# A change to a kernel

A Trainium2 kernel in Tile. Each change is traced through the code before it is run; then its result is given, and at the end why.

## The inputs

From the reference program:

~~~python
D_MODEL = 1024
BATCH = 1
SEQ = 256
DEPTH = 2
DEC_BATCH = 8
DEC_SEQ = 8
PAST_LEN = 1024
PAGE_SIZE = 128
MIX_W = D_MODEL
SSD_W = MIX_W // 2
SSD_HD = 64
SSD_H = SSD_W // SSD_HD
SSD_N = 128
SSD_G = 2
SSD_CONV = 4
SSD_CHUNK = 128
SSD_CONV_DIM = SSD_W + 2 * SSD_G * SSD_N
POOL_W = MIX_W // 4
POOL_WINDOWS = (2, 4, 8, 16)
POOL_GC = POOL_W // len(POOL_WINDOWS)
POOL_KEEP = max(POOL_WINDOWS) - 1
NSA_W = MIX_W // 4
NSA_HD = 64
NSA_H = NSA_W // NSA_HD
CMP_STRIDE = 16
CMP_LEN = 2 * CMP_STRIDE
CMP_HID = 2 * NSA_HD
SLC_BLOCK = 64
N_SELECT = 16
WINDOW = 512
Q_BLOCK = 128
ROPE_DIM = NSA_HD // 4
ROPE_THETA = 500000.0
D_FF = 4 * D_MODEL
FFN_CONV = 3
RMS_EPS = 1e-6
OFF_Z = SSD_W
OFF_XBC = OFF_Z + SSD_CONV_DIM
OFF_DT = OFF_XBC + SSD_H
OFF_POOL = OFF_DT + POOL_W
OFF_Q = OFF_POOL + NSA_W
OFF_KV = OFF_Q + 6 * NSA_HD
IN_W = OFF_KV + 3 * NSA_H
IN_SPLITS = (OFF_Z, OFF_XBC, OFF_DT, OFF_POOL, OFF_Q, OFF_KV)
kernel_name = 'hymba_ssd_pool_nsa_decode_step'
~~~

## The kernel

This version passes the check below. Parts that the changes do not touch are left out, as marked.

~~~python
import numpy as np
D, T, L = 1024, 320, 2
TOK = [(0, 128), (128, 128), (256, 64)]
NEG = -1.0e30
EPS = 1e-6
_o = 0
for _n, _w in (("ID", 128), ("ONE", 128), ("TRI", 128), ("TRIU", 128), ("TRIS", 64), ("TRIUS", 64), ("GM", 128), ("SEL", 256), ("REP", 192),
               ("CAU", 128), ("CMP", 32), ("HS", 12), ("NEW", 8), ("WOLD", 8), ("COS", 24), ("SIN", 24), ("RW", 2),
               ("IC", 32), ("J1", 14), ("BM", 4)):
    globals()["C_" + _n] = _o
    _o += _w
NCST = _o
# ... lines 13 to 29 left out
    same = q[:, None] // 8 == q[None] // 8
# ... lines 31 to 41 left out
    for qt in range(2):
# ... lines 43 to 61 left out
def prep(a):
    cc = np.ascontiguousarray
    A = {}
# ... lines 65 to 67 left out
    vec, wg, wd, wna, wnb, w1, w2, pw = [], [], [], [], [], [], [], []
    for l in range(L):
# ... lines 70 to 101 left out
        pk = lambda w, k: np.asarray(w).reshape(16, 2, 64, k).transpose(1, 2, 0, 3).reshape(128, 16 * k)
# ... lines 103 to 107 left out
        w2.append(np.concatenate([np.asarray(a['nsa_w2_k'][l]), np.asarray(a['nsa_w2_v'][l]),
                                  pk(a['nsa_pe_k'][l], 1), pk(a['nsa_pe_v'][l], 1), bd.reshape(128, 256)], 1))
    A["wd"] = cc(np.stack(wd))
    A["vec"], A["wg"], A["wna"], A["wnb"] = cc(np.stack(vec)), cc(np.stack(wg)), cc(np.stack(wna)), cc(np.stack(wnb))
    A["w1"], A["w2"] = cc(np.stack(w1)), cc(np.stack(w2))
    c = np.asarray(a['cache_nsa_kv'])
    A["ccmp"] = cc(c.reshape(L, 80, 64, 2, 4, 64)[:, :, :, :, :2].transpose(0, 1, 3, 5, 2, 4).reshape(L, 80, 128, 128))
    ks = c[:, :, :, 2].reshape(L, 80, 2, 64, 64).transpose(0, 1, 2, 4, 3).reshape(L, 80, 128, 64)
    A["cslc"] = cc(np.concatenate([ks, c[:, :, :, 3]], 3))
    A["pt"] = cc(np.asarray(a['page_table']).reshape(1, 64))
    w = np.asarray(a['state_nsa_win'])
# ... lines 119 to 125 stand in the diff
    A["s_ssm"] = cc(np.asarray(a['state_ssm']).transpose(0, 4, 1, 2, 3).reshape(L, 128, 8, 512))
    return A
def post(o):
    cc = np.ascontiguousarray
    y = o["o_y"].transpose(2, 1, 0).reshape(T, D)
    rows = o["o_rows"]
    rp = rows[:, :, :2].transpose(0, 2, 1, 3).reshape(L, 256, 6, 64)
# ... lines 133 to 137 left out
    return (cc(y[None, :256]), cc(y[256:].reshape(8, 8, D)), cc(rp[:, None, :, :4]), cc(rs[:, :, :, :4]),
            cc(rp[:, None, :, 4:]), cc(wins), cc(cv[:, None, :3]), cc(cv[:, 3:].reshape(L, 8, 3, 1024)),
            cc(o["o_ssp"].reshape(L, 128, 8, 64).transpose(0, 2, 3, 1)[:, None]),
            cc(o["o_sss"].reshape(L, 128, 8, 8, 64).transpose(0, 2, 3, 4, 1)),
            cc(po[:, None, :15]), cc(po[:, 15:].reshape(L, 8, 15, 256)),
            cc(ff[:, None, :2]), cc(ff[:, 2:].reshape(L, 8, 2, 4096)))
def build(ctx, tc, nc, A):
    from types import SimpleNamespace
    import concourse.bass as bass
    from concourse import mybir
    F32, F32R, I32 = mybir.dt.float32, mybir.dt.float32r, mybir.dt.int32
    AF, OP = mybir.ActivationFunctionType, mybir.AluOpType
    X, XY = mybir.AxisListType.X, mybir.AxisListType.XY
    PE, DVE, ACT, POOL, SP = nc.tensor, nc.vector, nc.scalar, nc.gpsimd, nc.sync
    def pool(n, b, **k):
# ... lines 153 to 170 stand in the diff
    sd = pool("sd", 3, space=bass.MemoryType.PSUM)
    def n2(shape, name):
        return n2_p.tile(shape, F32, name=name, tag="n2")
    def d2(name):
        return d2_p.tile([128, 512], F32, name=name, tag="d2")
    def tmp(name):
        return tmp_p.tile([128, 455], F32, name=name, tag="tmp")
    def pairs(name, n=2):
        ts = [A_p.tile([128, 2, T], F32, name=name, tag="A") for _ in range(n)]
        return ts, [ts[i // 2][:, i % 2] for i in range(2 * n)]
    def n1(name):
# ... lines 182 to 187 stand in the diff
        return sd.tile([128, 512], F32, name=name, tag="sd")
    xd = dram.tile([128, 8, T], F32, name="xd")
    def load_x(src):
        ts, x = pairs("x", 4)
        for i in range(4):
            SP.dma_start(ts[i], src[:, 2 * i:2 * i + 2])
        return x
    x = load_x(A["xT"])
    cst = one.tile([128, NCST], F32, name="cst")
    pt = one.tile([1, 64], I32, name="pt")
    ident = cst[:, C_ID:C_ID + 128]
    ones = cst[:, C_ONE:C_ONE + 128]
    def mm(out, l, r, start=True, stop=True):
        return PE.matmul(out, l, r, start=start, stop=stop, skip_group_check=True)
    def transpose(out, in_):
        k = in_.shape[0]
        return PE.transpose(out, in_, ident[:k, :k])
    def tt(eng, out, a, b, op):
        return eng.tensor_tensor(out, a, b, op)
    def samp(ap, w, o, n):
        return ap.rearrange("p (b w) -> p b w", w=w)[:, :, o:o + n]
    def b8(ap):
        return ap.rearrange("p (b q) -> p b q", q=8)
    def hp(a):
        return a.rearrange("p (h d) -> p h d", h=8)
    def rms(S, width):
        ps = sdt("ss")
        for j, (t0, n) in enumerate(TOK):
            mm(ps[:n, j:j + 1], S[:, t0:t0 + n], ones[:, 0:1])
        v = s2.tile([128, 3], F32, name="ms", tag="ms")
# ... lines 218 to 223 left out
        for _ in range(3):
            tt(DVE, t, y, y, OP.mult)
            DVE.scalar_tensor_tensor(t, t, -0.5, v, op0=OP.mult, op1=OP.mult)
            DVE.scalar_tensor_tensor(y, t, 1.5, y, op0=OP.add, op1=OP.mult)
        pb = sdt("rb")
        for j, (t0, n) in enumerate(TOK):
            dg = tmp("dg")[:, :128]
            DVE.tensor_scalar(dg[:n, :n], ident[:n, :n], y[:n, j:j + 1], None, op0=OP.mult)
            mm(pb[:, t0:t0 + n], ones[:n, :], dg[:n, :n])
        rb = s2.tile([128, T], F32, name="rb", tag="rb")
        ACT.activation(rb, pb[:, :T], AF.Copy)
        return y, rb
    def split_into(h, lo, src):
        ACT.activation(h, src, AF.Copy)
        tt(DVE, lo, src, h.bitcast(F32), OP.subtract)
# ... lines 239 to 246 stand in the diff
        ps = (big, sd, ns)[slot].tile([128, 512], F32, name="mt", tag=("big", "sd", "ns")[slot])
        h, lo = hl
        n = len(xh)
        for k in range(n):
            s = slice(step * k + off, step * k + off + 128)
            mm(ps[:, :T], h[:, s], xh[k], start=k == 0, stop=False)
            mm(ps[:, :T], h[:, s], xl[k], start=False, stop=False)
            mm(ps[:, :T], lo[:, s], xh[k], start=False, stop=k == n - 1)
        return ps
    def sq_acc(S, src, first, eng):
        if first:
            ACT.activation(S, src, AF.Square)
        else:
            q = tmp("sq")[:, :T]
            ACT.activation(q, src, AF.Square)
            tt(eng, S, S, q, OP.add)
    def prenorm(x, wcol, vec, upd):
        xh = xn_p.tile([128, 8, T], F32R, name="xh", tag="xh")
        xl = xn_p.tile([128, 8, T], F32R, name="xl", tag="xl")
        S = s2.tile([128, T], F32, name="S", tag="S")
        for k in range(8):
# ... lines 268 to 270 left out
            ACT.activation(xh[:, k], x[k], AF.Identity, scale=w)
# ... lines 272 to 274 left out
    def updater(mixo, w, rb):
        def f(x, k):
            t = tmp("xt")[:, :T]
            DVE.scalar_tensor_tensor(t, mixo[k], w(k), rb, op0=OP.mult, op1=OP.mult)
# ... lines 279 to 285 stand in the diff
                SP.dma_start(t[:, i], A[src][l, bass.ds(r, 1)].rearrange("o p c -> (o p) c"))
        return t
    def params(l):
        c = SimpleNamespace(l=l)
        c.vec = s2.tile([128, NV], F32, name="vec", tag="vec")
        SP.dma_start(c.vec, A["vec"][l])
        c.V = lambda i: c.vec[:, i:i + 1]
# ... lines 293 to 303 stand in the diff
            pss = [nst("nat") for _ in TOK]
            for k in range(8):
                if k % 2 == 0:
                    hh, ll = wsplit(A[src][l][:, k:k + 2].rearrange("p k c -> p (k c)"), 2 * width)
                s = slice((k % 2) * width, (k % 2) * width + width)
                for (t0, n), ps in zip(TOK, pss):
                    mm(ps[:n, :width], c.xh[k][:, t0:t0 + n], hh[:, s], start=k == 0, stop=False)
                    mm(ps[:n, :width], c.xl[k][:, t0:t0 + n], hh[:, s], start=False, stop=False)
# ... lines 312 to 329 stand in the diff
        tt(DVE, x1, t3, t2, OP.subtract)
        tt(DVE, t3, x2, cb, OP.mult)
        tt(DVE, x2, t3, t1, OP.add)
    def gates_dt(c):
        c.gt = gt = s1.tile([128, 3, 12], F32, name="gt", tag="gt")
        ACT.activation(gt, c.gd[:, :, 0:12], AF.Exp, scale=-1.0)
        DVE.tensor_scalar(gt, gt, 1.0, None, op0=OP.add)
        DVE.reciprocal(gt, gt)
        sh = [128, 3, 8]
        xd, e_, dn, s_, q_, dt, an = [s1.tile(sh, F32, name=n, tag=n) for n in ("xd", "e_", "dn", "s_", "q_", "dt", "an")]
        tt(DVE, xd, c.gd[:, :, 12:20], c.vec[:, None, V_DTB:V_DTB + 8].to_broadcast(sh), OP.add)
        DVE.tensor_scalar(e_, xd, -1.0, None, op0=OP.mult)
        tt(DVE, e_, xd, e_, OP.min)
        ACT.activation(e_, e_, AF.Exp)
        DVE.tensor_scalar(dn, e_, 2.0, None, op0=OP.add)
# ... lines 345 to 348 left out
        for i in (15, 13, 11, 9, 7, 5, 3):
            DVE.scalar_tensor_tensor(dn, dn, 1.0 / i, q_, op0=OP.add, op1=OP.mult)
        DVE.scalar_tensor_tensor(dn, dn, 1.0, s_, op0=OP.add, op1=OP.mult)
        DVE.tensor_scalar(xd, xd, 0.0, None, op0=OP.max)
        DVE.scalar_tensor_tensor(dt, dn, 2.0, xd, op0=OP.mult, op1=OP.add)
        ea = s1.tile([128, 8], F32, name="ea", tag="ea")
        ACT.activation(ea, c.vec[:, V_AL:V_AL + 8], AF.Exp)
        DVE.scalar_tensor_tensor(an, dt, -1.0, ea[:, None, :].to_broadcast(sh), op0=OP.mult, op1=OP.mult)
        c.dt, c.an = dt, an
    def xbc(c):
# ... lines 359 to 367 stand in the diff
            es = ext[:, 259:347]
            POOL.memset(ext[:, 0:3], 0.0)
            POOL.tensor_copy(samp(es, 11, 0, 3), scv[:, m])
            tt(DVE, ext[:, 3:259], ps[:, 0:256], c.rb[:, 0:256], OP.mult)
            tt(DVE, samp(es, 11, 3, 8), b8(ps[:, 256:T]), b8(c.rb[:, 256:T]), OP.mult)
            POOL.tensor_copy(ocv[:, m, 0:3], ext[:, 256:259])
            POOL.tensor_copy(ocv[:, m, 3:27].rearrange("p (b k) -> p b k", k=3), samp(es, 11, 8, 3))
            cv = tmp("cv")
            DVE.tensor_scalar(cv[:, 0:344], ext[:, 0:344], V(V_CW + 4 * m), None, op0=OP.mult)
            for k in range(1, 4):
                DVE.scalar_tensor_tensor(cv[:, 0:344], ext[:, k:k + 344], V(V_CW + 4 * m + k), cv[:, 0:344],
                                         op0=OP.mult, op1=OP.add)
            dst = c.xsT[m] if m < 4 else c.BC[m - 4]
            ACT.activation(dst[:, 0:256], cv[:, 0:256], AF.Silu, bias=V(V_CB + m))
            ACT.activation(b8(dst[:, 256:T]), samp(cv[:, 259:347], 11, 0, 8), AF.Silu, bias=V(V_CB + m))
        SP.dma_start(A["o_conv"][l], ocv)
    def zgate(c):
        _, c.sz = pairs("sz")
        for m in range(4):
            ps = mtile(wsplit(A["wg"][c.l, 4 + m // 2, m % 2]), c.xh, c.xl)
            tt(DVE, c.sz[m], ps[:, :T], c.rb, OP.mult)
# ... lines 389 to 397 stand in the diff
        for m in range(2):
            ps = mtile(wsplit(A["wg"][l, 6, m]), c.xh, c.xl)
            pex, ua, ub, pld = tmp("pex"), tmp("ua"), tmp("ub"), tmp("pld")
            es = pex[:, 271:455]
            POOL.memset(pex[:, 0:15], 0.0)
            POOL.tensor_copy(samp(es, 23, 0, 15), spl[:, m])
            tt(DVE, pex[:, 15:271], ps[:, 0:256], c.rb[:, 0:256], OP.mult)
            tt(DVE, samp(es, 23, 15, 8), b8(ps[:, 256:T]), b8(c.rb[:, 256:T]), OP.mult)
            POOL.tensor_copy(opl[:, m, 0:15], pex[:, 256:271])
            POOL.tensor_copy(opl[:, m, 15:135].rearrange("p (b k) -> p b k", k=15), samp(es, 23, 8, 15))
            tt(POOL, ua[:, 1:455], pex[:, 1:455], pex[:, 0:454], OP.add)
            if m == 0:
                tt(POOL, ub[hi_, 3:455], ua[hi_, 3:455], ua[hi_, 1:453], OP.add)
# ... lines 411 to 432 left out
    def ssd(c):
        l, V, an, dt, xsT, BC = c.l, c.V, c.an, c.dt, c.xsT, c.BC
        ps = sdt("ac")
# ... lines 436 to 445 left out
        for i, (t0, n, tri, triu) in enumerate(CH):
# ... lines 447 to 450 left out
            for hh in range(2):
                pa = sdt("abc")
# ... lines 453 to 511 left out
            else:
# ... lines 513 to 516 left out
                for q in range(2):
# ... lines 518 to 552 left out
                    sl = slice(256 + 32 * q, 288 + 32 * q)
# ... lines 554 to 560 left out
                    for m in range(4):
                        tt(POOL, xsT[m][:, sl], xsT[m][:, sl], yof[:, m], OP.add)
    def ssd_norm(c):
        ys = c.xsT
        S = s2.tile([128, T], F32, name="S", tag="S")
# ... lines 566 to 568 left out
        _, rs = rms(S, 512)
        for m in range(4):
            DVE.scalar_tensor_tensor(ys[m], ys[m], c.V(V_SN + m), rs, op0=OP.mult, op1=OP.mult)
            split_into(c.mh[:, m], c.ml[:, m], ys[m])
# ... lines 573 to 605 stand in the diff
            for kv in range(2):
                ps = nst("cs")
                pv = ps[:, 0:126].rearrange("p (b c) -> p b c", b=2)
                for kk in range(16):
                    hi, k8 = kk // 8, kk % 8
# ... lines 611 to 618 stand in the diff
            ACT.activation(c.cvb[g][:, b0:b0 + 2].rearrange("p b c -> p (b c)"), ps[:80, 0:128], AF.Copy)
    def nsa_prep(c):
        l, kvn, qn = c.l, c.kvn, c.qn
        pcl = n2([128, 2, 8, 16], "pcl")
        c.KT = KT = s1.tile([64, 528], F32, name="KT", tag="KT")
        c.qT = [n2([64, 4, 128], "qT") for _ in range(2)]
        kvd = n2([128, 2, 2, 2, 64], "kvd")
# ... lines 626 to 632 stand in the diff
                transpose(ps[:, 128 * i:128 * i + 128], kvd[:, j, i].rearrange("p u d -> p (u d)"))
            transpose(ps[:64, 256:384], kvn[:, j, 128:192])
            transpose(ps[:64, 384:512], kvn[:, j, 256:320])
            for i in range(2):
                for par in range(2):
                    r = slice(64 * par, 64 * par + 64)
                    v = ps[r, 128 * i:128 * i + 128].rearrange("p (c k u) -> p k c u", k=8, u=2)[:, :, :, par]
                    if par:
                        ACT.activation(pcl[r, i, :, 8 * j:8 * j + 8], v, AF.Copy)
                    else:
                        DVE.tensor_copy(pcl[r, i, :, 8 * j:8 * j + 8], v)
# ... lines 644 to 650 stand in the diff
        for kv in range(2):
            ps = nst("pc")
            for kk in range(16):
                hi, k8 = kk // 8, kk % 8
                mm(ps[:, 0:15], c.w1[kv][:, kk], pcl[:, kv, k8, hi:hi + 15], start=kk == 0, stop=kk == 15)
            ACT.activation(hc[:, kv, 0:15], ps[:, 0:15], AF.Gelu_apprx_tanh, bias=c.hb[:, kv:kv + 1])
        ps = nst("ckp")
        mm(ps[:64, 0:16], c.w2[:, 0:64], hc[:, 0, 0:16])
        DVE.tensor_copy(KT[:, 256:272], ps[:64, 0:16])
        ps = nst("cvp")
        hpd = n1("hpd").rearrange("p (h k) -> p h k", h=4)
        POOL.tensor_copy(hpd, hc[:, 1:2, :].to_broadcast([128, 4, 32]))
        mm(ps[:, 0:64], hpd.rearrange("p h k -> p (h k)"), c.w2[:, 64:128])
        c.cvd = s1.tile([128, 4, 64], F32, name="cvd", tag="cvd")
        POOL.memset(c.cvd, 0.0)
        for h in range(4):
            r = slice(32 * h, 32 * h + 32)
            DVE.tensor_copy(c.cvd[r, h], ps[r, 0:64])
        c.qsT = s1.tile([128, 8, 4, 8], F32, name="qsT", tag="qsT")
        ps = nst("qsT")
        for h in range(4):
# ... lines 672 to 719 stand in the diff
        DVE.tensor_scalar(sx, sx, 1e-30, None, op0=OP.max)
        DVE.reciprocal(sx, sx)
# ... lines 722 to 730 stand in the diff
        DVE.tensor_copy(pct, ps[:, 0:128])
        with tc.manual_schedule(engines={PE.engine}):
            pO = nst("O")
            for m in range(2):
                mm(pO[:, 128 * m:128 * m + 128], c.cvd[:, 2 * m:2 * m + 2].rearrange("p h d -> p (h d)"), pct,
                   start=m == 0, stop=False)
# ... lines 737 to 743 stand in the diff
                    ACT.activation(PT[:, :256 * nb], ps[:, :256 * nb], AF.Copy)
                else:
                    DVE.tensor_copy(PT[:, :256 * nb], ps[:, :256 * nb])
                r = 64 * (h % 2)
                for i in range(2 * nb):
                    o = 192 if i % 2 == 0 else 320
# ... lines 750 to 772 stand in the diff
        POOL.memset(Ps[:, 1095:1096], 0.0)
        ACT.activation(Ps[:, 1032:1095], pC[:, 264:327], AF.Exp, bias=nm[:, 0:1], accum_out=sx[:, 0:1])
        DVE.reciprocal(sx[:, 0:1], sx[:, 0:1])
        imp = s2.tile([128, 14], F32, name="imp", tag="imp")
        DVE.tensor_reduce(imp, Ps[:, 1036:1092].rearrange("p (j k) -> p j k", k=4), X, OP.add)
        tt(DVE, imp, imp, Ps[:, 1035:1088:4], OP.add)
        DVE.tensor_scalar(imp, imp, sx[:, 0:1], None, op0=OP.mult)
        pi = nst("imp")
        mm(pi[:, 0:14], cst[:, C_GM:C_GM + 128], imp)
        mn = s2.tile([128, 2], F32, name="mn", tag="mn")
        sj = s2.tile([128, 16], F32, name="sj", tag="sj")
        POOL.memset(sj, 0.0)
        DVE.tensor_reduce(mn[:, 0:1], pi[:, 0:14], X, OP.min)
        DVE.scalar_tensor_tensor(imp, pi[:, 0:14], mn[:, 0:1], cst[:, C_J1:C_J1 + 14], op0=OP.is_le, op1=OP.mult)
# ... lines 787 to 795 stand in the diff
        for b in B:
            mm(pB[o[b]].rearrange("p (a t) -> p a t", a=8), qsT[64:128, 4 * g + b], sl[b][64:128, :, 0:64])
        tt(DVE, Ps[:, 1024:1032], pC[:, 256:264], cst[:, C_NEW:C_NEW + 8], OP.add)
        for hf, p_ in ((0, pA), (1, pB)):
            tt(DVE, Ps[:, 0:1024].rearrange("p (a h t) -> p a h t", a=8, h=2)[:, :, hf],
               p_.rearrange("p (a t) -> p a t", a=8), sj[:, hf:16:2, None].to_broadcast([128, 8, 64]), OP.add)
        pg = nst("gs")
        mm(pg[:, 0:12], cst[:64, C_SEL + 128 * g:C_SEL + 128 * g + 128], c.gt[:64, 2])
        gs = s1.tile([128, 12], F32, name="gs", tag="gs")
        gr = s1.tile([128, 3], F32, name="gr", tag="gr")
        tt(DVE, gs, pg[:, 0:12], cst[:, C_HS:C_HS + 12], OP.mult)
        DVE.tensor_reduce(gr, gs.rearrange("p (h c) -> p c h", c=3), X, OP.add)
        parts = ((0, 1032, 1096), (2, 1096, 1616), (1, 0, 1032))
        for i, a, b in parts:
            if i:
                DVE.tensor_reduce(nm[:, i:i + 1], Ps[:, a:b], X, OP.max, negate=True)
                ACT.activation(Ps[:, a:b], Ps[:, a:b], AF.Exp, bias=nm[:, i:i + 1], accum_out=sx[:, i:i + 1])
# ... lines 813 to 819 stand in the diff
            ps = nst("pTs")
            PT = n2([128, 4, 128], "PT")
            cnt = min(4, 13 - i0)
            rows = 128 if i0 < 12 else 80
            for i in range(cnt):
                transpose(ps[:rows, 128 * i:128 * i + 128], srcs[i0 + i])
            v = ps[:rows, 0:128 * cnt].rearrange("p (i r) -> p i r", r=128)
            if i0 % 8:
                ACT.activation(PT[:rows, 0:cnt], v, AF.Copy)
            else:
# ... lines 830 to 843 stand in the diff
        t0 = 256 + 32 * g
        for hf in range(2):
            r = slice(64 * hf, 64 * hf + 64)
            DVE.tensor_copy(c.nT[r, :, t0:t0 + 32].rearrange("p m (b q) -> p m b q", q=8),
                            ps[r, 0:128].rearrange("p (b h q) -> p h b q", b=4, h=4)[:, hf::2])
    def out_proj(c):
        mhk, mlk = [c.mh[:, k] for k in KO], [c.ml[:, k] for k in KO]
        _, mixo = pairs("mixo", 4)
        S = s2.tile([128, T], F32, name="S", tag="S")
        for m in range(8):
            ps = mtile(wsplit(A["wg"][c.l, 7 + m // 2, m % 2]), mhk, mlk)
            ACT.activation(mixo[m], ps[:, :T], AF.Copy)
            sq_acc(S, ps[:, :T], m == 0, DVE)
        _, rb = rms(S, D)
        return updater(mixo, lambda k: c.V(V_MPOST + k), rb)
    def ffn(c, x, upd):
        l, V = c.l, c.V
        xh, xl, S = prenorm(x, V_FPRE, c.vec, upd)
        _, rb = rms(S, D)
        _, fo = pairs("fo", 4)
        acts = []
        def gate_val(m, sff, off):
# ... lines 866 to 887 left out
            acts.append((hl[:, 0], hl[:, 1]))
        S2 = s2.tile([128, T], F32, name="S", tag="S")
        def down(q):
            ks = acts[4 * q:4 * q + 4]
            for mg in range(4):
                hl = wsplit(A["wd"][l, 4 * q + mg])
                for m in (2 * mg, 2 * mg + 1):
                    ps = mtile(hl, [a[0] for a in ks], [a[1] for a in ks], 256, 128 * (m % 2), ROT[m])
                    if q == 0:
                        ACT.activation(fo[m], ps[:, :T], AF.Copy)
                    else:
                        tt(DVE, fo[m], fo[m], ps[:, :T], OP.add)
                    if q == 7:
                        sq_acc(S2, fo[m], m == 0, DVE)
# ... lines 902 to 910 stand in the diff
                    SP.dma_start(A["o_ffn"][l][:, 4 * q - 4:4 * q + 4], off)
            if q:
                down(q - 1)
        _, rb = rms(S2, D)
# ... lines 915 to 919 left out
    for l in range(L):
        c.xh, c.xl, S = prenorm(x, V_MPRE, c.vec, upd)
        if l == 0:
            SP.dma_start(cst, A["cst"])
        else:
# ... lines 925 to 946 stand in the diff
        c.mh = xn_p.tile([128, 8, T], F32R, name="mh", tag="xh")
        c.ml = xn_p.tile([128, 8, T], F32R, name="ml", tag="xl")
        pool_out(c)
        for m in range(2):
            split_into(c.mh[:, 6 + m], c.ml[:, 6 + m], c.nT[:, m])
        ssd_norm(c)
        SP.dma_start(A["o_winold"][l], A["wnat"][l][:, 8:512])
        upd = out_proj(c)
        x = load_x(xd if l else A["xT"])
# ... lines 956 to 961 stand in the diff
            compress(n, (2, 3))
            c = n
    for k in range(8):
        upd(x, k)
        SP.dma_start(A["o_y"][:, k], x[k])
# ... lines 967 to 974 left out
    A = {n: nc.dram_tensor(n, v.shape, mybir.dt.from_np(v.dtype), kind="ExternalInput").ap() for n, v in arrays.items()}
# ... lines 976 to 981 left out
~~~

## The check

Each version is built for the chip and then run in the instruction-level simulator with its race detector on. The run must end, and the outputs must be finite and agree with the reference within bounds. A version can fail by a data race, a semaphore race, a deadlock, NaN or inf, wrong values, a read of memory that it has not written, or a refusal by the build. The simulator fills memory that was never written with NaN and refuses most reads of bytes that still belong to an earlier tile. Tile gives a tile its slot at its first write; tiles of one tag take their slots in the order in which the code first writes them, while other ready work may be reordered; a deadlock over slots is found when the kernel is built.

## Change 1, to the kernel above

~~~diff
--- before.py
+++ after.py
@@ -119,7 +119,7 @@
     A["wnat"] = cc(w.reshape(L, 8, 512, 128))
     wk = w[:, :, :, 0].reshape(L, 8, 2, 256, 64).transpose(0, 2, 4, 1, 3).reshape(L, 128, 8, 256)
     wv = w[:, :, :, 1].reshape(L, 8, 4, 128, 64).transpose(0, 3, 1, 2, 4).reshape(L, 128, 8, 256)
-    A["wst"] = cc(np.stack([wk, wv], 3))
+    A["wst"] = cc(np.stack([wk, wv], 1))
     A["s_conv"] = cc(np.asarray(a['state_ssd_conv']).reshape(L, 8, 3, 8, 128).transpose(0, 4, 3, 1, 2))
     A["s_pool"] = cc(np.asarray(a['state_pool']).reshape(L, 8, 15, 2, 128).transpose(0, 4, 3, 1, 2))
     A["s_ffn"] = cc(np.asarray(a['state_ffn_conv']).reshape(L, 8, 2, 32, 128).transpose(0, 4, 3, 1, 2))
@@ -153,18 +153,20 @@
         return ctx.enter_context(tc.tile_pool(name=n, bufs=b, **k))
     one = pool("one", 1)
     raw_p = pool("raw", 3)
-    whl = pool("whl", 3)
+    wh_p = pool("wh", 3)
+    wl_p = pool("wl", 2)
     xn_p = pool("xn", 1)
-    c8_p = pool("c8", 3)
-    w8_p = pool("w8", 2)
+    w8_p = pool("w8", 6)
     A_p = pool("A", 14)
-    n2_p = pool("n2", 7)
+    n2_p = pool("n2", 4)
+    wv_p = pool("wv", 1)
     n1_p = pool("n1", 3)
     d2_p = pool("d2", 4)
     d1_p = pool("d1", 4)
     tmp_p = pool("tmp", 6)
     s1 = pool("s1", 1)
     s2 = pool("s2", 2)
+    io_p = pool("io", 3)
     dram = pool("dram", 1, space=bass.MemoryType.DRAM)
     big = pool("big", 2, space=bass.MemoryType.PSUM)
     ns = pool("ns", 3, space=bass.MemoryType.PSUM)
@@ -182,6 +184,8 @@
         return n1_p.tile([128, 128], F32, name=name, tag="n1")
     def d1(name, dt=F32):
         return d1_p.tile([128, 256], dt, name=name, tag="d1")
+    def io(name, n):
+        return io_p.tile([128, 270], F32, name=name, tag="io")[:, :n]
     def nst(name):
         return ns.tile([128, 512], F32, name=name, tag="ns")
     def sdt(name):
@@ -239,8 +243,8 @@
     def wsplit(src, width=1024):
         w = raw_p.tile([128, 1024], F32, name="raw", tag="raw")
         SP.dma_start(w[:, :width], src)
-        h = whl.tile([128, 1024], F32R, name="wh", tag="wh")
-        lo = whl.tile([128, 1024], F32R, name="wl", tag="wl", bufs=2)
+        h = wh_p.tile([128, 1024], F32R, name="wh", tag="wh")
+        lo = wl_p.tile([128, 1024], F32R, name="wl", tag="wl")
         split_into(h[:, :width], lo[:, :width], w[:, :width])
         return h, lo
     def mtile(hl, xh, xl, step=128, off=0, slot=0):
@@ -279,7 +283,7 @@
             tt(POOL if k % 2 else DVE, x[k], x[k], t, OP.add)
         return f
     def gather(l, src, g):
-        t = c8_p.tile([128, 16, 128], F32, name="cache", tag="c8")
+        t = w8_p.tile([128, 16, 128], F32, name="cache", tag="w8")
         with tc.manual_schedule(engines={SP.engine}):
             for i in range(16):
                 r = SP.value_load(pt[0:1, 16 * g + i:16 * g + i + 1], min_val=0, max_val=79)
@@ -293,11 +297,12 @@
         return c
     def natural(c):
         l = c.l
-        c.qn = s1.tile([128, 3, 256], F32, name="qn", tag="qn")
+        c.q2 = [A_p.tile([128, j, 256], F32, name="qn", tag="A") for j in (2, 1)]
+        c.qn = [c.q2[0][:, 0], c.q2[0][:, 1], c.q2[1][:, 0]]
         c.gd = s1.tile([128, 3, 20], F32, name="gd", tag="gd")
         c.kvn = s1.tile([128, 3, 384], F32, name="kvn", tag="kvn")
-        for t_ in (c.qn, c.gd, c.kvn):
-            POOL.memset(t_[64:128, 2], 0.0)
+        for t_ in (c.qn[2], c.gd[:, 2], c.kvn[:, 2]):
+            POOL.memset(t_[64:128], 0.0)
         rn8 = s1.tile([128, 3], F32, name="rn8", tag="rn8")
         DVE.tensor_scalar(rn8, c.rn, 0.125, None, op0=OP.mult)
         for src, width in (("wna", 276), ("wnb", 384)):
@@ -312,18 +317,18 @@
                     mm(ps[:n, :width], c.xh[k][:, t0:t0 + n], ll[:, s], start=False, stop=k == 7)
             for j, ((t0, n), ps) in enumerate(zip(TOK, pss)):
                 if src == "wna":
-                    ACT.activation(c.qn[:n, j], ps[:n, :256], AF.Copy, scale=rn8[:n, j:j + 1])
+                    ACT.activation(c.qn[j][:n], ps[:n, :256], AF.Copy, scale=rn8[:n, j:j + 1])
                     DVE.tensor_scalar(c.gd[:n, j], ps[:n, 256:276], c.rn[:n, j:j + 1], None, op0=OP.mult)
                 else:
                     ACT.activation(c.kvn[:n, j], ps[:n, :384], AF.Copy, scale=c.rn[:n, j:j + 1])
-    def rope(t, heads, stride, tag):
-        co = cst[:, C_COS:C_COS + 24].rearrange("p (j d) -> p j d", j=3)
-        si = cst[:, C_SIN:C_SIN + 24].rearrange("p (j d) -> p j d", j=3)
+    def rope(t, j0, nj, heads, stride):
+        co = cst[:, C_COS + 8 * j0:C_COS + 8 * (j0 + nj)].rearrange("p (j d) -> p j d", j=nj)
+        si = cst[:, C_SIN + 8 * j0:C_SIN + 8 * (j0 + nj)].rearrange("p (j d) -> p j d", j=nj)
         v = t.rearrange("p j (h s) -> p j h s", s=stride)
         x1, x2 = v[:, :, :, 0:8], v[:, :, :, 8:16]
-        sh = [128, 3, heads, 8]
+        sh = [128, nj, heads, 8]
         cb, sb = co[:, :, None, :].to_broadcast(sh), si[:, :, None, :].to_broadcast(sh)
-        t1, t2, t3 = [s1.tile(sh, F32, name="rp", tag=f"rp{i}{tag}") for i in range(3)]
+        t1, t2, t3 = [tmp("rp")[:, :8 * nj * heads].rearrange("p (j h s) -> p j h s", j=nj, h=heads) for i in range(3)]
         tt(DVE, t1, x1, sb, OP.mult)
         tt(DVE, t2, x2, sb, OP.mult)
         tt(DVE, t3, x1, cb, OP.mult)
@@ -359,9 +364,9 @@
         l, V = c.l, c.V
         _, c.xsT = pairs("xsT")
         _, c.BC = pairs("BC")
-        scv = s1.tile([128, 8, 8, 3], F32, name="scv", tag="scv")
+        scv = io("scv", 192).rearrange("p (m b k) -> p m b k", m=8, b=8)
         SP.dma_start(scv, A["s_conv"][l])
-        ocv = s1.tile([128, 8, 27], F32, name="ocv", tag="ocv")
+        ocv = io("ocv", 216).rearrange("p (m k) -> p m k", m=8)
         for m in range(8):
             ps = mtile(wsplit(A["wg"][l, m // 2, m % 2]), c.xh, c.xl)
             ext = tmp("ext")
@@ -389,9 +394,9 @@
             ACT.activation(c.sz[m], c.sz[m], AF.Silu)
     def pooling(c):
         l = c.l
-        spl = s1.tile([128, 2, 8, 15], F32, name="spl", tag="spl")
+        spl = io("spl", 240).rearrange("p (m b k) -> p m b k", m=2, b=8)
         SP.dma_start(spl, A["s_pool"][l])
-        opl = s1.tile([128, 2, 135], F32, name="opl", tag="opl")
+        opl = io("opl", 270).rearrange("p (m k) -> p m k", m=2)
         ic = cst[:, C_IC:C_IC + 32].rearrange("p (m t) -> p m t", m=2)
         lo_, hi_ = slice(0, 64), slice(64, 128)
         c.pld = []
@@ -573,33 +578,27 @@
     def load_w1(c):
         c.w2 = s1.tile([128, 416], F32, name="w2", tag="w2")
         SP.dma_start(c.w2, A["w2"][c.l])
+        ck = s1.tile([128, 4, 80], F32, name="ckT", tag="ckT")
+        c.ckT = [ck[0:64], ck[64:128]]
+        c.cvb = [s1.tile([80, 4, 64], F32, name="cvb", tag=f"cvb{g}") for g in range(2)]
         c.w1 = []
         for kv in range(2):
             w = w8_p.tile([128, 16, 128], F32, name="w1", tag="w8")
             SP.dma_start(w, A["w1"][c.l, kv].rearrange("p (k c) -> p k c", k=16))
             c.w1.append(w)
+    def enc_bias(c):
         c.hb = s1.tile([128, 2], F32, name="hb", tag="hb")
+        ps = nst("hb")
         for kv in range(2):
-            acc = n1("pa")
             for kk in range(16):
-                s = c.w2[:, 128 + 16 * kv + kk:129 + 16 * kv + kk]
-                if kk == 0:
-                    POOL.tensor_scalar(acc, c.w1[kv][:, kk], s, None, op0=OP.mult)
-                else:
-                    t = n1("pat")
-                    POOL.tensor_scalar(t, c.w1[kv][:, kk], s, None, op0=OP.mult)
-                    tt(POOL, acc, acc, t, OP.add)
-            ps = nst("hb")
-            mm(ps[:, 0:1], acc, ones[:, 0:1])
-            DVE.tensor_copy(c.hb[:, kv:kv + 1], ps[:, 0:1])
-    def compress(c, units):
+                o = 128 + 16 * kv + kk
+                mm(ps[:, kv:kv + 1], c.w1[kv][:, kk], c.w2[:, o:o + 1], start=kk == 0, stop=kk == 15)
+        DVE.tensor_copy(c.hb, ps[:, 0:2])
+    def compress(c, units, chs=None):
         l = c.l
-        if not hasattr(c, "ckT"):
-            c.ckT = [s1.tile([64, 4, 80], F32, name="ckT", tag=f"ckT{g}") for g in range(2)]
-            c.cvb = [s1.tile([80, 4, 64], F32, name="cvb", tag=f"cvb{g}") for g in range(2)]
         for gg in units:
             g, b0 = gg // 2, 2 * (gg % 2)
-            ch = gather(l, "ccmp", gg)
+            ch = chs.pop(0) if chs else gather(l, "ccmp", gg)
             chv = ch.rearrange("p a c -> p (a c)").rearrange("p (b c s) -> p b c s", b=2, s=16)
             hT = n2([128, 512], "hT")[:, :320].rearrange("p (v b c) -> p v b c", v=2, b=2)
             POOL.memset(hT, 0.0)
@@ -611,8 +610,9 @@
                     mm(pv, c.w1[kv][:, kk], chv[:, :, hi:hi + 63, 2 * k8 + kv], start=kk == 0, stop=kk == 15)
                 ACT.activation(hT[:, kv, :, 8:71], pv, AF.Gelu_apprx_tanh, bias=c.hb[:, kv:kv + 1])
             ps = nst("cks")
-            mm(ps[:64, 0:160], c.w2[:, 0:64], hT[:, 0].rearrange("p b c -> p (b c)"))
-            ACT.activation(c.ckT[g][:, b0:b0 + 2].rearrange("p b c -> p (b c)"), ps[:64, 0:160], AF.Copy)
+            r = slice(64 * g, 64 * g + 64)
+            mm(ps[r, 0:160], c.w2[:, 0:64], hT[:, 0].rearrange("p b c -> p (b c)"))
+            ACT.activation(c.ckT[g][:, b0:b0 + 2].rearrange("p b c -> p (b c)"), ps[r, 0:160], AF.Copy)
             ps = nst("cvs")
             for b in range(2):
                 mm(ps[:80, 64 * b:64 * b + 64], hT[:, 1, b], c.w2[:, 64:128])
@@ -626,7 +626,7 @@
         qd = n2([64, 4, 2, 64], "qd")
         for u in range(2):
             POOL.tensor_copy(kvd[:, :, :, u], kvn[:, 0:2, 0:128].rearrange("p j (i d) -> p j i d", i=2))
-            POOL.tensor_copy(qd[:, :, u], qn[:64, 2].rearrange("p (h d) -> p h d", h=4))
+            POOL.tensor_copy(qd[:, :, u], qn[2][:64].rearrange("p (h d) -> p h d", h=4))
         for j in range(2):
             ps = nst("kT")
             for i in range(2):
@@ -644,7 +644,7 @@
             ACT.activation(KT[:, 272 * j:272 * j + 256], ps[:64, 256:512], AF.Copy)
             ps = nst("qT")
             for h in range(4):
-                transpose(ps[:64, 128 * h:128 * h + 128], qn[:, j, 64 * h:64 * h + 64])
+                transpose(ps[:64, 128 * h:128 * h + 128], qn[j][:, 64 * h:64 * h + 64])
             ACT.activation(c.qT[j], ps[:64].rearrange("p (h t) -> p h t", h=4), AF.Copy)
         hc = n1("hc")[:, :64].rearrange("p (v k) -> p v k", v=2)
         POOL.memset(hc, 0.0)
@@ -672,48 +672,53 @@
             transpose(ps[:, 64 * h:64 * h + 64], qd[:, h].rearrange("p u d -> p (u d)"))
         ACT.activation(c.qsT.rearrange("p b h q -> p h b q"),
                        ps[:, 0:256].rearrange("p (h b q) -> p h b q", h=4, b=8), AF.Copy)
+        c.nT = A_p.tile([128, 2, T], F32, name="nT", tag="A")
+    def new_rows(c):
+        kvn = c.kvn
         pk = nst("kn")
-        transpose(pk[:64, 0:64], kvn[:64, 2, 128:192])
-        transpose(pk[:64, 64:128], kvn[:64, 2, 256:320])
         for g in range(2):
             for i, o in ((0, 0), (1, 72)):
-                DVE.tensor_copy(c.ckT[g][:, :, o:o + 8], b8(pk[:64, 64 * i + 32 * g:64 * i + 32 * g + 32]))
+                k0 = 128 + 128 * i - 64 * g
+                transpose(pk[:, 128 * g + 64 * i:128 * g + 64 * i + 64], kvn[:64, 2, k0:k0 + 128])
+                DVE.tensor_copy(c.ckT[g][:, :, o:o + 8],
+                                b8(pk[64 * g:64 * g + 64, 128 * g + 64 * i + 32 * g:128 * g + 64 * i + 32 * g + 32]))
             for b in range(4):
                 r0 = 32 * g + 8 * b
                 for o, k in ((0, 192), (72, 320)):
                     SP.dma_start(c.cvb[g][o:o + 8, b], kvn[r0:r0 + 8, 2, k:k + 64])
-        c.nT = A_p.tile([128, 2, T], F32, name="nT", tag="A")
-    def nsa_prompt(c, qt):
-        kvn = c.kvn
+    def prompt_scores(c, qt):
         nb = qt + 1
-        Sx = w8_p.tile([128, 4, 528], F32, name="Sx", tag="w8")
+        Sx = w8_p.tile([128, 4, 512], F32, name="Sx", tag="w8")
+        Cx = n1("Cx")[:, :64].rearrange("p (h k) -> p h k", h=4)
+        c.Sx.append(Sx)
         for h in range(4):
             lq = c.qT[qt][:, h]
             for c0, cn in ((0, 272), (272, 256))[:nb]:
                 ps = nst("sc")
+                s0 = 256 if c0 else 0
                 mm(ps[:, :cn], lq, c.KT[:, c0:c0 + cn])
                 if nb == 1 or c0:
-                    tt(DVE, Sx[:, h, c0:c0 + 256].rearrange("p (s k) -> p s k", s=2),
+                    tt(DVE, Sx[:, h, s0:s0 + 256].rearrange("p (s k) -> p s k", s=2),
                        ps[:, :256].rearrange("p (s k) -> p s k", s=2),
                        cst[:, None, C_CAU:C_CAU + 128].to_broadcast([128, 2, 128]), OP.add)
                 else:
                     ACT.activation(Sx[:, h, 0:256], ps[:, :256], AF.Copy)
                 if c0 == 0:
-                    tt(DVE, Sx[:, h, 256:272], ps[:, 256:272], cst[:, C_CMP + 16 * qt:C_CMP + 16 * qt + 16], OP.add)
-        nm = s1.tile([128, 3, 4], F32, name="nm", tag="nm")
-        sx = s1.tile([128, 3, 4], F32, name="sx", tag="sx")
-        DVE.tensor_reduce(nm[:, 0], Sx[:, :, 256:272], X, OP.max)
+                    tt(DVE, Cx[:, h], ps[:, 256:272], cst[:, C_CMP + 16 * qt:C_CMP + 16 * qt + 16], OP.add)
+        nm = s2.tile([128, 3, 4], F32, name="nm", tag="nm")
+        sx = s2.tile([128, 3, 4], F32, name="sx", tag="sx")
+        DVE.tensor_reduce(nm[:, 0], Cx, X, OP.max)
         blk = []
         for h in range(4):
             for s in range(2):
                 v = Sx[:, h, 128 * s:128 * s + 128]
                 if qt:
-                    v = bass.AP(tensor=Sx.tensor, offset=v.offset, ap=[list(v.ap[0]), [272, 2], [1, 128]])
+                    v = bass.AP(tensor=Sx.tensor, offset=v.offset, ap=[list(v.ap[0]), [256, 2], [1, 128]])
                 blk.append((h, s, v))
                 DVE.tensor_reduce(nm[:, 1 + s, h:h + 1], v, XY if qt else X, OP.max)
         DVE.tensor_scalar(nm, nm, -1e29, -1.0, op0=OP.max, op1=OP.mult)
         for h in range(4):
-            ACT.activation(Sx[:, h, 256:272], Sx[:, h, 256:272], AF.Exp, bias=nm[:, 0, h:h + 1],
+            ACT.activation(Cx[:, h], Cx[:, h], AF.Exp, bias=nm[:, 0, h:h + 1],
                            accum_out=sx[:, 0, h:h + 1])
         for h, s, v in blk:
             ACT.activation(v, v, AF.Exp, bias=nm[:, 1 + s, h:h + 1], accum_out=sx[:, 1 + s, h:h + 1])
@@ -722,9 +727,12 @@
         tt(DVE, sx, sx, c.gt[:, qt].rearrange("p (h c) -> p c h", c=3), OP.mult)
         Pc = n1("Pc").rearrange("p (h k) -> p h k", h=4)
         POOL.memset(Pc, 0.0)
-        tt(POOL, Pc[:, :, 0:16], Sx[:, :, 256:272], sx[:, 0, :, None].to_broadcast([128, 4, 16]), OP.mult)
+        tt(POOL, Pc[:, :, 0:16], Cx, sx[:, 0, :, None].to_broadcast([128, 4, 16]), OP.mult)
         for h, s, v in blk:
             DVE.tensor_scalar(v, v, sx[:, 1 + s, h:h + 1], None, op0=OP.mult)
+        c.Pc.append(Pc)
+    def prompt_out(c, qt):
+        kvn, nb, Sx, Pc = c.kvn, qt + 1, c.Sx[qt], c.Pc[qt]
         ps = nst("pct")
         transpose(ps[:, 0:128], Pc.rearrange("p h k -> p (h k)"))
         pct = n1("pct")
@@ -737,7 +745,7 @@
             for h in range(4):
                 ps = nst("pT")
                 for i in range(2 * nb):
-                    c0 = 128 * (i % 2) + 272 * (i // 2)
+                    c0 = 128 * i
                     transpose(ps[:, 128 * i:128 * i + 128], Sx[:, h, c0:c0 + 128])
                 PT = n2([128, 512], "PT")
                 if h % 2:
@@ -750,23 +758,26 @@
                     mm(pO[r:r + 64, 128 * (h // 2):128 * (h // 2) + 128], kvn[:, i // 2, o:o + 64],
                        PT[:, 128 * i:128 * i + 128], start=False, stop=i == 2 * nb - 1)
         ACT.activation(c.nT[:, :, 128 * qt:128 * qt + 128], pO[:, 0:256].rearrange("p (m t) -> p m t", m=2), AF.Copy)
-    def nsa_sample(c, g):
-        l, qsT = c.l, c.qsT
-        sls = [gather(l, "cslc", 2 * g + i) for i in range(2)]
-        sl = [sls[b // 2][:, 8 * (b % 2):8 * (b % 2) + 8] for b in range(4)]
-        ws = [n2([128, 2, 256], "ws") for _ in range(4)]
-        for b in range(4):
-            SP.dma_start(ws[b], A["wst"][l][:, 4 * g + b])
+    def sample_load(c, g):
+        c.ws[g] = [wv_p.tile([128, 4, 256], F32, name=n, tag=n) for n in ("wk", "wv")]
+        for kv in range(2):
+            SP.dma_start(c.ws[g][kv], A["wst"][c.l, kv][:, 4 * g:4 * g + 4])
+        c.sl[g] = []
+        for t in [gather(c.l, "cslc", 2 * g + i) for i in range(2)]:
+            c.sl[g] += [t[:, 0:8], t[:, 8:16]]
+    def sample_scores(c, g):
+        l, qsT, ws, sl = c.l, c.qsT, c.ws[g], c.sl[g]
+        Ps = c.Ps[g] = w8_p.tile([128, 1616], F32, name="Ps", tag="w8")
         pC, pD = nst("sC"), nst("sD")
         o = [slice(32 * b, 32 * b + 32) for b in range(4)]
         B = range(4)
         for b in B:
-            mm(pC[o[b], 256:336], qsT[0:64, 4 * g + b], c.ckT[g][:, b])
-        for b in B:
-            mm(pC[o[b], 0:256], qsT[0:64, 4 * g + b], ws[b][0:64, 0])
-        for b in B:
-            mm(pD[o[b], 0:256], qsT[64:128, 4 * g + b], ws[b][64:128, 0])
-        Ps = w8_p.tile([128, 1616], F32, name="Ps", tag="w8")
+            mm(pC[o[b], 256:336], qsT[64 * g:64 * g + 64, 4 * g + b], c.ckT[g][:, b])
+        pw = (pC, pD) if g == 0 else (pD, pC)
+        for hf in (g, 1 - g):
+            r = slice(64 * hf, 64 * hf + 64)
+            for b in B:
+                mm(pw[hf][o[b], 0:256], qsT[r, 4 * g + b], ws[0][r, b])
         nm = s2.tile([128, 3], F32, name="nms", tag="nms")
         sx = s2.tile([128, 3], F32, name="sxs", tag="sxs")
         DVE.tensor_reduce(nm[:, 0:1], pC[:, 264:327], X, OP.max, negate=True)
@@ -787,9 +798,9 @@
         DVE.tensor_reduce(mn[:, 1:2], imp, X, OP.max)
         DVE.tensor_scalar(sj[:, 1:15], imp, mn[:, 1:2], NEG, op0=OP.is_equal, op1=OP.mult)
         tt(DVE, Ps[:, 1096:1104], pC[:, 328:336], cst[:, C_NEW:C_NEW + 8], OP.add)
-        tt(DVE, Ps[:, 1104:1112], pC[:, 0:8], cst[:, C_WOLD:C_WOLD + 8], OP.add)
-        DVE.tensor_copy(Ps[:, 1112:1360], pC[:, 8:256])
-        DVE.tensor_copy(Ps[:, 1360:1616], pD[:, 0:256])
+        tt(DVE, Ps[:, 1104:1112], pw[0][:, 0:8], cst[:, C_WOLD:C_WOLD + 8], OP.add)
+        ACT.activation(Ps[:, 1112:1360], pw[0][:, 8:256], AF.Copy)
+        DVE.tensor_copy(Ps[:, 1360:1616], pw[1][:, 0:256])
         pA, pB = nst("sA"), nst("sB")
         for b in B:
             mm(pA[o[b]].rearrange("p (a t) -> p a t", a=8), qsT[0:64, 4 * g + b], sl[b][0:64, :, 0:64])
@@ -813,7 +824,11 @@
                 DVE.reciprocal(sx[:, i:i + 1], sx[:, i:i + 1])
             tt(DVE, sx[:, i:i + 1], sx[:, i:i + 1], gr[:, i:i + 1], OP.mult)
             DVE.tensor_scalar(Ps[:, a:b], Ps[:, a:b], sx[:, i:i + 1], None, op0=OP.mult)
-        srcs = [Ps[:, 1104 + 128 * k:1232 + 128 * k] for k in range(4)] + [Ps[:, 128 * a:128 * a + 128] for a in range(8)]
+    def sample_out(c, g):
+        Ps, ws, sl = c.Ps[g], c.ws[g], c.sl[g]
+        o = [slice(32 * b, 32 * b + 32) for b in range(4)]
+        B = range(4)
+        srcs = [Ps[:, 128 * a:128 * a + 128] for a in range(8)] + [Ps[:, 1104 + 128 * k:1232 + 128 * k] for k in range(4)]
         srcs += [Ps[:, 1024:1104]]
         pO = nst("Os")
         for i0 in range(0, 13, 4):
@@ -830,14 +845,14 @@
                 DVE.tensor_copy(PT[:rows, 0:cnt], v)
             for i in range(i0, i0 + cnt):
                 for b in B:
-                    if i < 4:
-                        v, r = ws[b][:, 1, 64 * i:64 * i + 64], 128
-                    elif i < 12:
-                        v, r = sl[b][:, i - 4, 64:128], 128
+                    if 8 <= i < 12:
+                        v, r = ws[1][:, b, 64 * (i - 8):64 * (i - 8) + 64], 128
+                    elif i < 8:
+                        v, r = sl[b][:, i, 64:128], 128
                     else:
                         v, r = c.cvb[g][:, b], 80
                     mm(pO[o[b], 0:64], PT[:r, i - i0, o[b]], v, start=i == 0, stop=i == 12)
-        os_ = s2.tile([128, 2, 64], F32, name="os_", tag="os_")
+        os_ = n1("os_").rearrange("p (a d) -> p a d", a=2)
         ACT.activation(os_, pO[:, None, 0:64].to_broadcast([128, 2, 64]), AF.Copy)
         ps = nst("oT")
         transpose(ps[:, 0:128], os_.rearrange("p a d -> p (a d)"))
@@ -902,9 +917,9 @@
         for q in range(9):
             if q < 8:
                 if q % 2 == 0:
-                    sff = s2.tile([128, 8, 8, 2], F32, name="sff", tag="sff")
+                    sff = io("sff", 128).rearrange("p (m b k) -> p m b k", m=8, b=8)
                     SP.dma_start(sff, A["s_ffn"][l][:, 4 * q:4 * q + 8])
-                    off = s2.tile([128, 8, 18], F32, name="off", tag="off")
+                    off = io("off", 144).rearrange("p (m k) -> p m k", m=8)
                 for i in range(4):
                     gate_val(4 * q + i, sff, off)
                 if q % 2:
@@ -925,22 +940,47 @@
             for k in range(8):
                 SP.dma_start(xd[:, k], x[k])
         c.rn, c.rb = rms(S, D)
+        c.Sx, c.Pc, c.Ps, c.ws, c.sl = [], [], {}, {}, {}
         natural(c)
-        rope(c.qn, 4, 64, "q")
-        rope(c.kvn, 3, 128, "k")
+        rope(c.q2[0], 0, 2, 4, 64)
+        rope(c.q2[1], 2, 1, 4, 64)
+        rope(c.kvn, 0, 3, 3, 128)
         SP.dma_start(A["o_rows"][l], c.kvn)
         gates_dt(c)
         if l == 0:
             SP.dma_start(pt, A["pt"])
             load_w1(c)
-            compress(c, range(4))
-        nsa_prep(c)
-        p0 = tc.cur_priority
-        nsa_prompt(c, 0)
-        nsa_prompt(c, 1)
-        nsa_sample(c, 0)
-        nsa_sample(c, 1)
-        xbc(c)
+            enc_bias(c)
+            chs = [gather(l, "ccmp", i) for i in range(2)]
+            nsa_prep(c)
+            prompt_scores(c, 0)
+            compress(c, (0, 1), chs)
+            xbc(c)
+            prompt_out(c, 0)
+            compress(c, (2, 3))
+            new_rows(c)
+            prompt_scores(c, 1)
+            sample_load(c, 0)
+            prompt_out(c, 1)
+            sample_scores(c, 0)
+            sample_load(c, 1)
+            sample_scores(c, 1)
+            sample_out(c, 0)
+            sample_out(c, 1)
+        else:
+            nsa_prep(c)
+            new_rows(c)
+            sample_load(c, 0)
+            prompt_scores(c, 0)
+            prompt_scores(c, 1)
+            prompt_out(c, 0)
+            sample_scores(c, 0)
+            prompt_out(c, 1)
+            sample_load(c, 1)
+            sample_scores(c, 1)
+            sample_out(c, 0)
+            sample_out(c, 1)
+            xbc(c)
         ssd(c)
         zgate(c)
         pooling(c)
@@ -956,6 +996,7 @@
         if l + 1 < L:
             n = params(l + 1)
             load_w1(n)
+            enc_bias(n)
             compress(n, (0, 1))
         upd = ffn(c, x, upd)
         if l + 1 < L:
~~~

### Trace

1. Hunks in order.
- `wst` stacks on axis 1, giving (L,2,128,8,256).
- Pools: `whl` splits into `wh`/`wl`; `c8` goes; `w8` 2→6; `n2` 7→4; new `wv` (1) and `io` (3).
- `wsplit` and `gather` use the new pools.
- `natural`/`rope`: q moves to two tag "A" tiles, rope temporaries to `tmp`.
- `scv`, `ocv`, `spl`, `opl`, `sff`, `off` move to `io`.
- `load_w1`: one `ckT` tile, group 1 on partitions 64–127. `enc_bias`: bias by matmul.
- `nsa_prep`/`new_rows` split; the prompt routine is split in two, the sample routine in three. `Sx` is 512 wide with `Cx` apart; sample sources are reordered; `os_` moves to n1.
- The main loop is reordered per layer.

2. Space, bytes per partition. Added: w8 49152, n2 8192, wv 8192, io 3×1088=3264; sum 68800. Removed from the same pools: c8 24576, w8 2×8448=16896, n2 14336; sum 55808. Growth is 12992. Elsewhere removed: qn 3072, rope 1152+864, scv 768, ocv 864, spl 960, opl 1088, half of ckT 1280, sff 1024, off 1152, os_ 1024; total 13248. `nm`/`sx` in s2 add 128 padded. Net is −128, so it fits wherever the old version did.

3. `natural`: `c.qn[2]` is `q2[1][:, 0]`, [128,256]. The memset clears rows 64–127 and ACT writes rows 0–63. `q2[0]` is written for j=0,1. The rope widths are 8·2·4=64, 8·1·4=32 and 8·3·3=72, all below 455, and three live tiles fit in 6 `tmp` slots. The cos offset `C_COS + 8 * j0` picks j=2 for the second call.

4. `enc_bias`: the old value was the sum over p and kk of w1[p,kk,m]·w2[p,o]; the new matmul chain forms the same sum. Does the kv=1 start clear column 0? The Trainium skill's PSUM page says `first_mm` clears bits and not data, and column 0's group is already finished. Closed.

5. `ckT` in halves. In `compress`, g=1 writes `ps[64:128, 0:160]` with M=64, column tile 64, and ACT copies partitions 64–127 to 64–127. In `new_rows`, g=1,i=0 has k0=64, so the transpose of columns 64:192 puts 128:192 on rows 64–127; i=1 has k0=192 and puts 256:320 there. g=0,i=1 reads 256:384, inside the width 384. The token slice is `128g+64i+32g`, 32 wide, which selects tokens 32g to 32g+31. Correct.

Does `compress` overwrite the new rows, since it writes all 80 columns? Layer 0 calls `new_rows` after `compress(c, (2, 3))`; layer 1's four units finish in the previous iteration. Order kept.

6. `sample_scores` operands: `qd` holds both copies u=0,1, so `qsT[64:128]` equals the low half and matches `ckT[1]` on partitions 64–127. Do two row tiles meet in one bank? The Trainium skill's PSUM page warns of an error there. g=0: compressed and hf=0 from rows 0–63 to pC, hf=1 to pD. g=1: compressed and hf=1 from rows 64–127 to pC, hf=0 to pD. Each bank sees one row tile. `pw[0]` is always hf=0, so 1104:1360 and 1360:1616 take the right halves.

7. Window loads: `A["wst"][l, kv][:, 4g:4g+4]` is [128,4,256], matching the tile. `ws[0][r, b]` is the key half and `ws[1][:, b, 64(i-8):…]` the value block. Sources 0–7 are selected blocks, 8–11 window, 12 the 80-row tail; the conditions agree, with start at i=0 and stop at i=12.

8. Prompt: qt=1 writes 0:256 and 256:512; the AP step 256 in `[256, 2]` and `c0 = 128 * i` agree. qt=0 touches only 0:256. `Cx` is filled for all four h before its reduction.

9. w8 order, layer 0, six slots: w1k, w1v, ch0, ch1, Sx0, ch2 fill them. ch3 takes ch0's slot and Sx1 takes ch1's, both released by `compress(c, (0, 1), chs)`. sl0 takes slots of Sx0/ch2/ch3/w1, all with earlier last readers. Ps0, sl1 and sl1b then stand beside Sx1: six. Ps1 needs Sx1, released by `prompt_out(c, 1)` earlier. Layer 1: sl0 twice, Sx0, Sx1, Ps0, sl1a make six; sl1b needs Sx0 and Ps1 needs Sx1, both read earlier. No cycle.

10. The `wv` pool has one slot per tag. The second "wv" DMA in `sample_load(c, 1)` waits for `sample_out(c, 0)`, which the code places after `sample_scores(c, 1)`. Does this close a cycle? By ns tag order, `sample_out(0)`'s PSUM tiles follow those of `sample_scores(1)`. That routine reads `ws[0]` (wk, free after `sample_scores(0)`), the gathers, `ckT` and Ps1, never `ws[1]`. The gathers stand after the blocked DMA in SP's code order, and would close a cycle only if SP issue were fixed in code order; they are other ready work with their own slots, and their manual block does not include the wv DMA. No printed dependence closes the cycle.

11. n2, four slots, by first write: kvd, qd, pcl, qT0, then qT1. qT1 needs kvd, last read by j=1's `kT` transposes, which come before qT1's write. hT then takes pcl/qd/qT0. PT has at least two slots in `prompt_out(0)`.

n1, three slots: layer 1 holds Pc0, Cx1, Pc1; pct0 takes Cx1's slot, whose readers end in `prompt_scores(1)`.

12. ns, three banks: pC, pD, pi; pA and pB can take pi's and pD's, since either `pw` order reads pD before pB. io: opl takes scv's slot after `xbc`, and off1 takes sff0's. Tag A gains two tiles while x is released: before `ssd`, q2 2, xsT 2, BC 2, nT 1 make at most 7 of 14.

13. Dropped `p0` has no reader in the printed lines. Ffn lines using `off` and `hl` are left out; their views keep the same shapes.

14. The riskiest access is the one-slot `wv` reload ahead of `sample_out(0)`; it closes because `sample_scores` reads only `ws[0][r, b]`. Layouts, banks, slots and space agree, so the forecast is a pass, with a slot deadlock as the residual risk.

Verdict before the run: it passes the check (chance of passing: 80 in 100).

### Result

The version passed the check.

## Why change 1 passed

A near version deadlocked:

~~~text
DeadlockException: Deadlock detected!
Tile ws_2451 (needed by I-2455, InstDMACopy from kernel.py::754) is waiting for a slot of tag 'n2' of pool 'n2' (bufs=7); all of that tag's slots are held by ws_1988, ws_1989, ws_1990, ws_1991, ws_2448, ws_2449, ws_2450.
Tile sj_10148 (needed by I-10149, InstMemset from kernel.py::784) is waiting for a slot of tag 'sj' (without tag= or offset=, a tile's tag is its name) of pool 's2' (bufs=2); all of that tag's slots are held by sj_2812, sj_9688.
[cut]
~~~

From that version to this one (the hunks that bear on the fault; 16 others are left out):

~~~diff
--- before.py
+++ after.py
@@ -120,5 +120,5 @@
     wk = w[:, :, :, 0].reshape(L, 8, 2, 256, 64).transpose(0, 2, 4, 1, 3).reshape(L, 128, 8, 256)
     wv = w[:, :, :, 1].reshape(L, 8, 4, 128, 64).transpose(0, 3, 1, 2, 4).reshape(L, 128, 8, 256)
-    A["wst"] = cc(np.stack([wk, wv], 3))
+    A["wst"] = cc(np.stack([wk, wv], 1))
     A["s_conv"] = cc(np.asarray(a['state_ssd_conv']).reshape(L, 8, 3, 8, 128).transpose(0, 4, 3, 1, 2))
     A["s_pool"] = cc(np.asarray(a['state_pool']).reshape(L, 8, 15, 2, 128).transpose(0, 4, 3, 1, 2))
@@ -153,10 +153,12 @@
         return ctx.enter_context(tc.tile_pool(name=n, bufs=b, **k))
     one = pool("one", 1)
-    raw_p = pool("raw", 4)
+    raw_p = pool("raw", 3)
     wh_p = pool("wh", 3)
+    wl_p = pool("wl", 2)
     xn_p = pool("xn", 1)
     w8_p = pool("w8", 6)
     A_p = pool("A", 14)
-    n2_p = pool("n2", 7)
+    n2_p = pool("n2", 4)
+    wv_p = pool("wv", 1)
     n1_p = pool("n1", 3)
     d2_p = pool("d2", 4)
@@ -750,7 +760,7 @@
         ACT.activation(c.nT[:, :, 128 * qt:128 * qt + 128], pO[:, 0:256].rearrange("p (m t) -> p m t", m=2), AF.Copy)
     def sample_load(c, g):
-        c.ws[g] = [n2([128, 2, 256], "ws") for _ in range(4)]
-        for b in range(4):
-            SP.dma_start(c.ws[g][b], A["wst"][c.l][:, 4 * g + b])
+        c.ws[g] = [wv_p.tile([128, 4, 256], F32, name=n, tag=n) for n in ("wk", "wv")]
+        for kv in range(2):
+            SP.dma_start(c.ws[g][kv], A["wst"][c.l, kv][:, 4 * g:4 * g + 4])
         c.sl[g] = []
         for t in [gather(c.l, "cslc", 2 * g + i) for i in range(2)]:
@@ -763,9 +773,10 @@
         B = range(4)
         for b in B:
-            mm(pC[o[b], 256:336], qsT[0:64, 4 * g + b], c.ckT[g][:, b])
-        for b in B:
-            mm(pC[o[b], 0:256], qsT[0:64, 4 * g + b], ws[b][0:64, 0])
-        for b in B:
-            mm(pD[o[b], 0:256], qsT[64:128, 4 * g + b], ws[b][64:128, 0])
+            mm(pC[o[b], 256:336], qsT[64 * g:64 * g + 64, 4 * g + b], c.ckT[g][:, b])
+        pw = (pC, pD) if g == 0 else (pD, pC)
+        for hf in (g, 1 - g):
+            r = slice(64 * hf, 64 * hf + 64)
+            for b in B:
+                mm(pw[hf][o[b], 0:256], qsT[r, 4 * g + b], ws[0][r, b])
         nm = s2.tile([128, 3], F32, name="nms", tag="nms")
         sx = s2.tile([128, 3], F32, name="sxs", tag="sxs")
@@ -835,8 +846,8 @@
             for i in range(i0, i0 + cnt):
                 for b in B:
-                    if i < 4:
-                        v, r = ws[b][:, 1, 64 * i:64 * i + 64], 128
-                    elif i < 12:
-                        v, r = sl[b][:, i - 4, 64:128], 128
+                    if 8 <= i < 12:
+                        v, r = ws[1][:, b, 64 * (i - 8):64 * (i - 8) + 64], 128
+                    elif i < 8:
+                        v, r = sl[b][:, i, 64:128], 128
                     else:
                         v, r = c.cvb[g][:, b], 80
~~~

The riskiest place is the second window load. `sample_load(c, 1)` is coded before `sample_out(c, 0)`, which still reads the group 0 values.

In the near version all four `ws` tiles of a group came from `n2` (`bufs=7`). The message shows ws_1988 to ws_1991 and ws_2448 to ws_2450 holding all seven slots while ws_2451 waits. The first four can be freed only after `sample_out(c, 0)` reads `ws[b][:, 1, ...]`. That routine needs `PT`, also tag `n2`, first written after ws_2451. `sample_scores(c, 1)` also needs ws_2451 and precedes `sample_out(c, 0)` on tag `ns`. Each waits for the other. The `sj` line is likely a consequence.

The rule, from the task's statement, is that tiles of one tag take slots in code order of first write; a slot returns only after its tile's last use.

Here `wv_p.tile([128, 4, 256], F32, name=n, tag=n) for n in ("wk", "wv")` takes the windows off `n2` and separates keys from values. `wk` is free after `sample_scores(c, 0)`, so its reload proceeds. The `wv` reload waits for `sample_out(c, 0)`, but `sample_scores(c, 1)` reads only `ws[0][r, b]`, and `PT` no longer queues behind it.

The trace in hindsight. Step 10 decided it: it named the one-slot `wv` reload and closed it with the `ws[0]` reads. Step 11 counts `n2` without windows but does not say that `PT` once queued behind them. The byte totals recount to 68800, 55808, 12992 and 13248, net −128. Step 10's view that SP need not issue in code order was a guess about the scheduler; the result settles that the build found an order with no cycle. Step 13 rested in part on left-out lines. The pass settles nothing about row-tile bank use on the chip; step 6 rests on the Trainium skill there.

To carry over. When a load for the next group is moved ahead of the current group's last readers, count the slots of its tag with both groups alive, and check whether those readers first need a later tile of that same tag.
